# A change to a kernel

A Trainium2 kernel in Tile. Each change is traced through the code before it is run; then its result is given, and at the end why.

## The inputs

From the reference program:

~~~python
D_MODEL = 1024
BATCH = 1
SEQ = 2048
DEPTH = 1
DEC_BATCH = 1
DEC_SEQ = 4096
PAST_LEN = 128
HEAD_DIM = 64
MIX_W = D_MODEL
A_HEADS = 4
A_W = A_HEADS * HEAD_DIM
LORA = 64
B_HEADS = 4
B_W = B_HEADS * HEAD_DIM
DILATED_PAIRS = ((128, 1), (512, 4), (2048, 16))
C_HEADS = 8
C_KV_HEADS = 2
C_QW = C_HEADS * HEAD_DIM
C_KVW = C_KV_HEADS * HEAD_DIM
C_RADIUS = 128
ROPE_THETA = 10000.0
RMS_EPS = 1e-5
HEADNORM_EPS = 64e-5
NEG_INF = -1e30
SHIFT_SPLITS = (A_W, A_W, A_W, LORA, LORA, LORA, LORA)
TSHIFT_W = sum(SHIFT_SPLITS)
REST_SPLITS = (A_W, B_W, B_W, B_W, B_W, C_QW, C_KVW, C_KVW, C_QW)
IN_W = TSHIFT_W + sum(REST_SPLITS)
kernel_name = "hybrid_bidir_rwkv7_dilated_swa_encoder"
_drawn_inputs = setup_inputs
def setup_inputs(seed: int = 0) -> dict:
    key = jax.random.key(seed)
    ks = jax.random.split(key, 20)
    nrm = jax.random.normal
    f32 = jnp.float32
    return {
        "x_prompt": nrm(ks[0], (BATCH, SEQ, D_MODEL), f32),
        "x_sample": nrm(ks[1], (DEC_BATCH, DEC_SEQ, D_MODEL), f32),
        "norm_g": 1.0 + 0.1 * nrm(ks[2], (DEPTH, D_MODEL), f32),
        "w_in": nrm(ks[3], (DEPTH, D_MODEL, IN_W), f32) * D_MODEL ** -0.5,
        "tshift_mu": jax.random.uniform(ks[4], (DEPTH, TSHIFT_W), f32),
        "rwkv_w0": -2.0 + nrm(ks[5], (DEPTH, 2, A_W), f32),
        "rwkv_w2": 0.1 * nrm(ks[6], (DEPTH, 2, LORA, A_W), f32),
        "rwkv_a0": 0.5 * nrm(ks[7], (DEPTH, 2, A_W), f32),
        "rwkv_a2": 0.1 * nrm(ks[8], (DEPTH, 2, LORA, A_W), f32),
        "rwkv_k_k": 0.85 + 0.05 * nrm(ks[9], (DEPTH, A_W), f32),
        "rwkv_k_a": 1.0 + 0.05 * nrm(ks[10], (DEPTH, A_W), f32),
        "rwkv_r_k": 0.1 * nrm(ks[11], (DEPTH, A_HEADS, HEAD_DIM), f32),
        "ln_x_w": 1.0 + 0.1 * nrm(ks[12], (DEPTH, A_W), f32),
        "ln_x_b": 0.01 * nrm(ks[13], (DEPTH, A_W), f32),
        "attn_sink": 0.5 * nrm(ks[14], (DEPTH, C_HEADS), f32),
        "w_out": nrm(ks[15], (DEPTH, MIX_W, D_MODEL), f32) * MIX_W ** -0.5,
        "final_g": 1.0 + 0.1 * nrm(ks[16], (D_MODEL,), f32),
    }
def setup_inputs(seed=0):
    import zlib
    import numpy as np
    out = dict(_drawn_inputs(seed))
    spreads = {}
    factors = {'rwkv_w2': 2.828,
     'rwkv_k_k': 200.0,
     'rwkv_k_a': 2.923,
     'ln_x_b': 8.0,
     'attn_sink': 104.382}
    for name, (base, spread) in spreads.items():
        noise = np.random.default_rng([zlib.crc32(name.encode()), seed]).standard_normal(out[name].shape)
        drawn = base * np.exp(spread * noise) if base else spread * noise
        out[name] = __import__('jax').numpy.asarray(drawn.astype(out[name].dtype))
    for name, factor in factors.items():
        out[name] = (out[name] * factor).astype(out[name].dtype)
    return out
~~~

## The kernel

This version passes the check below. Parts that the changes do not touch are left out, as marked.

~~~python
import math
import concourse.bass as bass
import concourse.tile as tile
from concourse import mybir
from concourse.masks import make_identity
F32 = mybir.dt.float32
F32R = mybir.dt.float32r
F16 = mybir.dt.float16
I32 = mybir.dt.int32
AF = mybir.ActivationFunctionType
ALU = mybir.AluOpType
AX = mybir.AxisListType
PSUM = bass.MemoryType.PSUM
DRAM = bass.MemoryType.DRAM
D = 1024
NK = 8
BLK = 512
# ... lines 18 to 20 left out
def rotating(*engines):
    state = [0]
# ... lines 23 to 27 left out
def load_split(env, pool, psp, stage, src, ncol, fs, dest, gvec, extra=0, ptag="ps", done=None, quick=False):
    nc = env.nc
    ng = (ncol + 511) // 512
    for g in range(ng):
        c0, c1 = g * 512, min(ncol, g * 512 + 512)
        n = c1 - c0
        hi, lo = dest(g, n)
        w = stage()
        for half in range(2):
# ... lines 37 to 44 left out
        nc.vector.tensor_reduce(m1, mx, axis=AX.X, op=ALU.max, apply_absolute_value=True)
# ... lines 46 to 75 left out
def norm_xhat(env, sq, b, pool, psp, out, quick=False):
    nc = env.nc
    nm = f"{sq.n}{b}"
    tok = slice(b * BLK, (b + 1) * BLK)
    rs = pool.tile([128, BLK], F32, tag="rs", name=f"rs{nm}", bufs=1)
    xs = []
    acc = rs
    for k in range(NK):
        xs.append(env.xpool.tile([128, BLK], F32, tag="xt", name=f"xt{nm}{k}", bufs=8))
        env.dma().dma_start(xs[k], sq.xT[128 * k:128 * k + 128, tok]) if quick else \
            nc.sync.dma_start(xs[k], sq.xT[128 * k:128 * k + 128, tok])
        s = acc if k == 0 else pool.tile([128, BLK], F32, tag="tmp", name=f"sq{nm}{k}", bufs=6)
# ... lines 88 to 91 left out
    ps = psp.tile([128, BLK], F32, tag="ps", name=f"pss{nm}")
# ... lines 93 to 99 left out
    ps = psp.tile([128, BLK], F32, tag="ps", name=f"psr{nm}")
# ... lines 101 to 113 left out
def split_xhat(env, pool, xt, rs, k, nm, nx, out, place=None, later=False):
# ... lines 115 to 126 left out
def load_xhat(env, sq, b, pool, nx, n, xpool=None, place=None):
    nc = env.nc
    nm = f"{sq.n}{b}"
# ... lines 130 to 154 left out
    g0 = pool.tile([128, n], F32, tag="tmp", name="g0" + nm, bufs=env.ntmp)
    nc.scalar.activation(g0, ps, AF.Copy, scale=half)
    th = pool.tile([128, n], F32, tag="tmp", name="gth" + nm, bufs=env.ntmp)
    nc.scalar.activation(th, g0, AF.Tanh)
    nc.vector.scalar_tensor_tensor(out, th, 1.0, g0, op0=ALU.add, op1=ALU.mult)
def rope(env, pool, t1, t2, cos, sin, nm, out=None):
    nc = env.nc
    P, n = t1.shape
    m = [pool.tile([128, n], F32, tag="tmp", name=f"rp{i}{nm}", bufs=env.ntmp) for i in range(4)]
# ... lines 164 to 172 left out
def lora_weights(env, W, pool, psp):
# ... lines 174 to 177 left out
        w = pool.tile([128, 2, 256], F32, tag="tmp", name="lora" + n, bufs=env.ntmp)
# ... lines 179 to 183 left out
    pt = psp.tile([128, BLK], F32, tag="ps", name="lora_pt")
# ... lines 185 to 199 left out
    pb = psp.tile([128, BLK], F32, tag="ps", name="lora_pb")
# ... lines 201 to 206 left out
    env.ls, env.li = q[:, 1:3], q[:, 3:5]
    env.l2 = []
    sa = pool.tile([128, 1], F32, tag="lsa", name="lora_sa", bufs=1)
    nc.vector.tensor_copy(sa, pb[:, 1:2])
    for i, w in enumerate(ws):
        hi, lo = (pool.tile([128, 2, 256], F16, tag="tmp", name=f"l2{i}{x}", bufs=env.ntmp) for x in "hl")
        sc = sa if i else q[:, 0:1]
        nc.scalar.activation(hi, w, AF.Copy, scale=sc)
        nc.vector.scalar_tensor_tensor(lo, w, sc, hi, op0=ALU.mult, op1=ALU.subtract)
        env.l2.append([env.dp.tile([128, 2, 256], F16, name=f"l2d{i}{x}") for x in "hl"])
# ... lines 217 to 219 left out
def weight_factors(env, name, ncol):
    W = Env()
# ... lines 222 to 229 left out
def split_ahead(env, W, pool, psp):
    nc = env.nc
    def dest(g, n):
        hi = env.wbuf[:, 16384:20480].rearrange("p (k e) -> p k e", k=NK)
        return [t[:, :, :n] for t in (hi, pool.tile([128, NK, 512], F16, tag="wd", name=f"wd{g}{W.name}", bufs=1))]
    def done(g, hi, lo):
        n = hi.shape[2]
        W.dram.append([env.dp.tile([128, NK, n], F16, name=f"wdr{i}{g}{W.name}") for i in range(2)])
# ... lines 238 to 245 left out
    for g, dr in enumerate(W.dram):
        for t, d in zip((W.h, W.l), dr):
            env.nc.sync.dma_start(t[:, :, 512 * g:512 * g + d.shape[2]], d)
def stage1(env, seqs):
    nc, tc = env.nc, env.tc
    with tc.tile_pool(name="s1st", bufs=2, reuse_waits="tile") as st, \
            tc.tile_pool(name="s1x", bufs=8, reuse_waits="tile") as env.xpool, \
            tc.tile_pool(name="s1w", bufs=1, reuse_waits="tile") as wp, \
            tc.tile_pool(name="s1a", bufs=4, space=PSUM, reuse_waits="tile") as acc, \
            tc.tile_pool(name="s1b", bufs=4, space=PSUM, reuse_waits="tile") as psp:
        W = weight_factors(env, "w_a", COLS_A)
        W.h = wp.tile([128, NK, COLS_A], F16, name="wh_a")
        W.l = wp.tile([128, NK, COLS_A], F16, name="wl_a")
        env.WB, env.WC = weight_factors(env, "w_b", COLS_B), weight_factors(env, "w_c", COLS_C)
        with tc.tile_pool(name="s1", bufs=2, reuse_waits="tile") as pool, tc.tile_pool(name="s1o", bufs=1, reuse_waits="tile") as op:
# ... lines 261 to 275 left out
            N = len(blocks)
# ... lines 277 to 332 left out
def shift_a(env, sq, b, raw, pool, op, psp):
    nc = env.nc
    nm = f"{sq.n}{b}"
# ... lines 336 to 338 left out
    lh = op.tile([128, 2, BLK // RB, 2, RB], F16, tag="vtok", name="lh" + nm)
    lh = lh[:, 0], lh[:, 1]
    rw = op.tile([128, 16, 64], F32, tag="rw", name=f"rw{nm}")
    for e in (2, 3, 4, 5, 0, 1, 6, 7):
        t = pool.tile([128, BLK], F32, tag="tmp", name=f"sht{nm}{e}", bufs=6)
        nc.gpsimd.tensor_tensor(t, raw[:, e, 0:BLK], raw[:, e, 2:BLK + 2], ALU.add)
        u = pool.tile([128, BLK], F32, tag="tmp", name=f"shu{nm}{e}", bufs=6)
        nc.scalar.activation(u, raw[:, e, 1:BLK + 1], AF.Copy, scale=env.mu1[:, e:e + 1])
        d = v[:, e - 4] if e in (4, 5) else op.tile([128, BLK], F32, tag="sho", name=f"sho{nm}{e}", bufs=2)
        nc.vector.scalar_tensor_tensor(d, t, env.mu2[:, e:e + 1], u, op0=ALU.mult, op1=ALU.add)
        if e == 6:
            nc.scalar.activation(d, d, AF.Tanh)
        if e >= 6:
            nc.scalar.activation(lh[0][:, :, e - 6, :], r4(d), AF.Copy, scale=env.ls[:, e - 6:e - 5])
            nc.vector.scalar_tensor_tensor(lh[1][:, :, e - 6, :], r4(d), env.ls[:, e - 6:e - 5], lh[0][:, :, e - 6, :],
                                           op0=ALU.mult, op1=ALU.subtract)
        elif e not in (4, 5):
            nc.sync.dma_start(sq.RKX[b][:, e], d)
        if e in (2, 3):
            i = e - 2
            kr = op.tile([128, BLK], F32, tag=f"kr{i}", name=f"kr{nm}{i}")
            nc.vector.tensor_scalar(kr, d, env.kk[:, i:i + 1], None, op0=ALU.mult)
            krs.append(kr)
            s = rw.rearrange("p h o -> p (h o)")[:, BLK * i:BLK * i + BLK]
            nc.scalar.activation(s, kr, AF.Square)
            sqs.append(s)
    for dr in range(2):
# ... lines 366 to 368 left out
    pss = psp.tile([128, BLK], F32, tag="ps", name=f"kss{nm}")
# ... lines 370 to 378 left out
    nc.scalar.activation(rw, rn[:, 1].rearrange("p (h o) -> p h o", o=1).to_broadcast([128, 16, 64]), AF.Copy)
    vt = op.tile([128, 4, 256], F32, tag="vtok", name="vt" + nm)
    for t in range(4):
        ps = psp.tile([128, BLK], F32, tag="ps", name=f"vp{nm}{t}")
        for i in range(2):
            nc.tensor.transpose(ps[:, 128 * i:128 * i + 128], v[:, i, 128 * t:128 * t + 128], env.ident)
# ... lines 385 to 387 left out
    for i in range(2):
        ps = psp.tile([128, BLK], F32, tag="ps", name=f"kp{nm}{i}")
        for t in range(4):
            j = 4 * t + 2 * i
            nc.tensor.transpose(ps[:, 128 * t:128 * t + 128], rw[:, j:j + 2].rearrange("p h o -> p (h o)"), env.ident)
        nc.vector.scalar_tensor_tensor(krs[i], krs[i], -1.0, ps, op0=ALU.mult, op1=ALU.mult)
        nc.sync.dma_start(sq.RKX[b][:, 4 + i], krs[i])
CH = 64
RB = 128
RATIO = (7, 7, 1)
FIRST = 3
ATM = (0, 1)
THP = 0
ARP = 0
PRE = 3
NC = RB // CH
def rwkv_consts(env, pool):
# ... lines 405 to 413 stand in the diff
    nc.vector.tensor_scalar(h[:, 4:8], env.a0, 0.5, None, op0=ALU.mult)
    env.w0h, env.a0h = h[:, 0:4], h[:, 4:8]
    q = pool.tile([128, 4], F32, name="kaq")
    nc.vector.tensor_scalar(q[:, 0:2], env.ka, 0.5, None, op0=ALU.mult)
    nc.vector.tensor_scalar(q[:, 2:4], env.ka, -0.5, 1.0, op0=ALU.mult, op1=ALU.add)
    env.ka1, env.ka2 = q[:, 0:2], q[:, 2:4]
    env.rkb = []
    for hp in range(2):
        t = pool.tile([128, 2], F32, name=f"rkb{hp}")
        nc.vector.tensor_tensor(t, env.bones[:, 0:128:64], env.rk[:, hp:hp + 1].to_broadcast([128, 2]), ALU.mult)
        env.rkb.append(t)
    def const(name, shape, dt=F32):
        t = pool.tile(shape, dt, name=name + "_sb")
        nc.sync.dma_start(t, I[name])
        return t
    env.atm = const("atmask", [128, 2, 2, 128], F16)
    env.lvm = const("lvmask", [128, 2, 5, 64], F16)
# ... lines 431 to 436 stand in the diff
    nc.vector.memset(sm[:, 1, :, 63:64], 0.0)
    env.scanm = sm.rearrange("p d c t -> p d (c t)")
def rwkv_prep(env, sq, dr, b, P):
    nc = env.nc
    nm = f"{sq.n}{dr}{b}"
    ld = P.ld.tile([128, 6, RB], F32, tag=f"ld{dr}", name="ld" + nm)
    lr = P.ld.tile([128, 2, RB], F16, tag=f"lr{dr}", name="lr" + nm)
    nc.sync.dma_start(lr, sq.LH[dr][b * RB // BLK][:, b % (BLK // RB)])
    nc.sync.dma_start(ld, sq.RKX[b * RB // BLK][:, :, b * RB % BLK:b * RB % BLK + RB])
# ... lines 446 to 452 stand in the diff
        tmp = lambda t: P.tmp.tile([128, RB], F32, tag=f"tmp{dr}", name=t + n, bufs=6)
        r, k, kk = ld[:, hp], ld[:, 2 + hp], ld[:, 4 + hp]
        ar = P.out.tile([128, NC, 2, CH], F32, tag=f"ar{dr}{hp}", name="ar" + n, bufs=3)
        bk = P.out.tile([128, NC, 2, CH], F32, tag=f"bk{dr}{hp}", name="bk" + n, bufs=2)
        pw = P.ps.tile([128, BLK], F32, tag="big", name="pw" + n)
# ... lines 458 to 464 stand in the diff
        nc.scalar.activation(ta, pw[:, RB:2 * RB], AF.Tanh, scale=env.li[:, 1:2], bias=env.a0h[:, j:j + 1])
        (nc.gpsimd if THP else nc.vector).tensor_scalar(th, th, 1.0, None, op0=ALU.add)
        cs = tmp("cs")
        m = env.scanm[:, dr, :RB]
        if dr == 0:
            nc.vector.tensor_tensor_scan(cs, m, th, 0.0, op0=ALU.mult, op1=ALU.add)
        else:
            nc.vector.tensor_tensor_scan(cs[:, ::-1], m[:, ::-1], th[:, ::-1], 0.0, op0=ALU.mult, op1=ALU.add)
        yield
        e2 = P.tmp.tile([128, NC, CH + 1], F32, tag=f"e2{dr}", name="e2" + n)
        o = 1 - dr
        nc.gpsimd.memset(e2[:, :, CH * dr:CH * dr + 1], 1.0)
        incl, excl = e2[:, :, o:o + CH], e2[:, :, dr:dr + CH]
        nc.scalar.activation(incl, c3(cs), AF.Exp, scale=-0.5 * EXP_C)
        e3 = tmp("e3")
        nc.scalar.activation(e3, cs, AF.Exp, scale=0.5 * EXP_C)
# ... lines 481 to 492 stand in the diff
        G.AR.append(ar)
        G.BK.append(bk)
        yield
    G.rks = rks
    return G
def rwkv_bonus(env, sq, dr, b, G, P):
# ... lines 499 to 514 stand in the diff
    Q.BT = P.grp.tile([128, 2, 2, 128], F32, tag=f"bt{dr}", name="bt" + nm)
    Q.VZ = []
# ... lines 517 to 533 stand in the diff
        else:
# ... lines 535 to 542 stand in the diff
    inv = lambda n: P.pi.tile([128, 4, 128], F32, tag=f"inv{dr}", name=n + nm)
    u3 = lambda x: x.rearrange("p (o t) -> p o t", o=1).to_broadcast([128, 4, 128])
    TU = P.tmp.tile([128, 2, 4, 128], F16, tag=f"TU{dr}", name="TU" + nm, bufs=1)
    M0 = P.tmp.tile([128, 4, 128], F16, tag=f"R{dr}", name="M0" + nm, bufs=1)
    nc.gpsimd.tensor_tensor(M0, NH, u3(env.lvm0[:, dr]), ALU.mult)
    pz = inv("pz")
    nc.tensor.matmul(pz, env.id16, u3(env.id16), start=True, stop=False, skip_group_check=True)
    for u in range(4):
        nc.tensor.matmul(pz[:, u, :], M0[:, u, :], env.id16, start=False, stop=True, skip_group_check=True)
    nc.scalar.activation(TU[:, 0], pz, AF.Copy)
    nc.gpsimd.tensor_tensor(TU[:, 1], M0, u3(env.id16), ALU.add)
    pxv = P.ps.tile([128, 4, CH], F32, tag="big", name="pxv" + nm)
# ... lines 555 to 565 stand in the diff
        w = 1 << i
        runs = lambda t, o: t.rearrange("p u (n a w) -> p u n a w", a=2, w=w)[:, :, :, o // w, :]
        oT, oU = (0, w) if dr == 0 else (w, 0)
        z4 = inv(f"pz{i}").rearrange("p u t -> p (u t)")[:, 0:256].rearrange("p (u t) -> p u t", u=4)
        for u in range(4):
            nc.tensor.matmul(z4[:, u, :], NH[:, u, :], half_runs(TU[:, 0, u, :], oT, w), start=True, stop=True)
        Z = P.zz[dr][:, i - 1]
        nc.vector.tensor_tensor(runs(Z, oT), z4.rearrange("p u (n w) -> p u n w", w=w),
                                env.lvm[:, dr, i - 1].rearrange("p (o n w) -> p o n w", o=1, w=w).to_broadcast([128, 4, 64 // w, w]),
                                ALU.mult)
        if i == 5:
            for j in range(2):
                for x, o in ((0, oU), (1, oT)):
                    d = 64 * j + o
                    nc.gpsimd.tensor_copy(TC[half[j], x, :, o:o + 32], TU[half[j], x, :, d:d + 32])
# ... lines 581 to 586 left out
        if i < 5:
            tu = pair(TU, 4, 128, [[2 * w, 256 // w], [1, w]])
            nc.vector.tensor_tensor(tu, tu, pt.rearrange("p a u (n w) -> p a (u n) w", w=w), ALU.add)
        else:
            for j in range(2):
                nc.vector.tensor_tensor(pair(TC[half[j]], 4, 64, [[64, 4], [1, 32]]),
                                        pair(TU[half[j], :, :, half[j]], 4, 128, [[128, 4], [1, 32]]),
                                        pt[half[j], :, :, 32 * j:32 * j + 32], ALU.add)
        yield
        if i == 2:
            pt = P.ps.tile([128, 2, 2, 128], F32, tag="big", name="pT" + nm)
            for hp in range(2):
                for c in range(2):
                    nc.tensor.transpose(pt[:, hp, c, :], f1(G.BK[hp][:, c]), env.ident)
# ... lines 601 to 617 stand in the diff
    nc = env.nc
# ... lines 619 to 655 stand in the diff
    scaled, ready = [], []
    def scale():
        for sq, n, b in steps:
            G = yield from rwkv_prep(env, sq, dr, b, P)
            rwkv_bonus(env, sq, dr, b, G, P)
            scaled.append(G)
            yield
    def invert():
        for sq, n, b in steps:
            G = scaled.pop(0)
            Q = yield from rwkv_group(env, sq, dr, b, G, P)
            ready.append((G, Q))
            yield
    first, second = scale(), invert()
# ... lines 670 to 675 left out
            next(first, 0)
    busy = [False]
    S = None
    for sq, n, b in steps:
        while not ready:
            prepare()
            yield
# ... lines 683 to 690 stand in the diff
            rwkv_chunk(env, sq, dr, b, c, S, G, Q, yt, P)
            yield
            for _ in range(10):
# ... lines 694 to 703 stand in the diff
    while gens:
        for g in list(gens):
            for _ in range(g[1]):
                try:
                    next(g[0])
                except StopIteration:
                    gens.remove(g)
                    break
def rwkv_post_load(env, sq, dr, b, P):
    nc = env.nc
    nm = f"{sq.n}{b}"
# ... lines 715 to 730 stand in the diff
    h3 = lambda a: a.rearrange("p c (h v) -> p (c h) v", v=64)
    bc = lambda a: a.rearrange("p (h o) -> p h o", o=1).to_broadcast([128, 2 * NC, 64])
    rb = lambda a: a.rearrange("p (o e) -> p o e", o=1).to_broadcast([128, NC, 128])
    nc.gpsimd.tensor_tensor(yf, yf, yb, ALU.add)
    st = P.post.tile([128, 3, 2 * NC], F32, tag=f"st{dr}", name="st" + nm)
    nc.vector.tensor_reduce(st[:, 0], h3(yf), axis=AX.X, op=ALU.add)
    nc.vector.tensor_scalar(st[:, 0], st[:, 0], 1.0 / 64, None, op0=ALU.mult)
    nc.vector.tensor_tensor(h3(yf), h3(yf), bc(st[:, 0]), ALU.subtract)
    nc.scalar.activation(yb, yf, AF.Square)
# ... lines 740 to 746 stand in the diff
    nc.gpsimd.tensor_tensor(v, v, rb(env.lnb), ALU.add)
    nc.vector.tensor_tensor(yf, yf, v, ALU.add)
    ps = P.ps.tile([128, NC, 2, CH], F32, tag="big", name=f"rp{nm}")
    for c in range(NC):
        nc.tensor.transpose(ps[:, c].rearrange("p a t -> p (a t)"), yf[:, c], env.ident)
    g4 = ga.rearrange("p a (c t) -> p a c t", t=CH)
    nc.vector.tensor_tensor(g4, g4, ps.rearrange("p c a t -> p a c t"), ALU.mult)
    nc.sync.dma_start(sq.MIX[:, 0:2, b * RB:(b + 1) * RB], ga)
def stage_rwkv(env, seqs, other=()):
    nc, tc = env.nc, env.tc
    P = env.P = Env()
    with tc.tile_pool(name="rwc", bufs=1, reuse_waits="tile") as cpool, tc.tile_pool(name="rws", bufs=2, reuse_waits="tile") as P.state, \
            tc.tile_pool(name="rwld", bufs=1, reuse_waits="tile") as P.ld, \
            tc.tile_pool(name="rwo", bufs=2, reuse_waits="tile") as P.out, tc.tile_pool(name="rwg", bufs=2, reuse_waits="tile") as P.grp, \
            tc.tile_pool(name="rwt", bufs=2, reuse_waits="tile") as P.tmp, tc.tile_pool(name="rwp", bufs=1, reuse_waits="tile") as P.post, \
            tc.tile_pool(name="rwpb", bufs=2, space=PSUM, reuse_waits="tile") as P.ps, \
            tc.tile_pool(name="rwpi", bufs=1, space=PSUM, reuse_waits="tile") as P.pi, \
            tc.tile_pool(name="rwpc", bufs=1, space=PSUM, reuse_waits="tile") as P.pc:
# ... lines 765 to 769 left out
        env.lnw = cpool.tile([128, 128], F32, name="lnw_sb")
        env.lnb = cpool.tile([128, 128], F32, name="lnb_sb")
        for t, n in ((env.lnw, "lnw"), (env.lnb, "lnb")):
            for hp in range(2):
                nc.sync.dma_start(t[64 * hp:64 * hp + 64], env.I[n][:, 128 * hp:128 * hp + 128].to_broadcast([64, 128]))
        P.nn = []
        for i in range(4):
            P.nn.append([cpool.tile([128, 4, 128], F16, name=f"N{j}{i}_sb") for j in "HL"])
            for t in P.nn[-1]:
                nc.vector.memset(t.bitcast(F32), 0.0)
        P.nn = [P.nn[0:2], P.nn[2:4]]
        P.zz = [cpool.tile([128, 5, 4, 128], F16, name=f"Z{i}_sb") for i in range(2)]
# ... lines 782 to 787 left out
PB = 256
def c_project(env, seqs, W, pool, acc):
# ... lines 790 to 792 left out
    for n, (sq, b) in enumerate(steps):
        xh, xl = nxt
        nm = f"c{sq.n}{b}"
        tok = slice(b * PB, (b + 1) * PB)
        t = lambda tag, n_: pool.tile([128, PB], F32, tag=tag, name=n_ + nm, bufs=1)
# ... lines 798 to 803 left out
        for g in range(2):
            ts = []
            for half in range(2):
                ps = proj(2 * g + half)
                ts.append(t(f"t{half}", f"q{half}{g}"))
                nc.scalar.activation(ts[half], ps, AF.Copy, scale=W.f8[:, 0:1])
# ... lines 810 to 813 left out
        ps = proj(4)
# ... lines 815 to 817 left out
        for half, o in enumerate(rope(env, pool, t1[:64], t2[:64], cs[:64, 0], cs[:64, 1], "k" + nm)):
# ... lines 819 to 836 left out
def b_project(env, seqs, W, pool, acc):
# ... lines 838 to 840 left out
    for n, (sq, b) in enumerate(steps):
        xh, xl = nxt
        nm = f"b{sq.n}{b}"
# ... lines 844 to 850 left out
        for i in range(2):
            ts = []
            for half in range(2):
                ps = proj(2 * i + half)
                ts.append(pool.tile([128, PB], F32, tag=f"t{half}", name=f"q{i}{half}{nm}", bufs=1))
# ... lines 856 to 874 left out
def c_attend(env, sq, P):
# ... lines 876 to 881 left out
        nm = f"{sq.n}{b}"
# ... lines 883 to 926 left out
        ps = P.ps.tile([128, BLK], F32, tag="s", name=f"s{h}{u.nm}")
# ... lines 928 to 934 left out
    def turn(w, h):
        u = units[w]
        n = 128 * u.nk
        pp = P.pt.tile([128, BLK], F32, tag="t", name=f"ct{h}{u.nm}")
# ... lines 939 to 966 left out
    def finish(w):
# ... lines 968 to 973 left out
        pp = P.ps.tile([128, 4, 128], F32, tag="s", name=f"py{sq.n}{qt}")
# ... lines 975 to 982 left out
    env.ntmp = 4
# ... lines 984 to 991 left out
    T = sq.T
    nm = f"{sq.n}{h}"
# ... lines 994 to 1011 left out
def b_values(env, sq, h, br, d, P):
# ... lines 1013 to 1021 left out
    for run in runs:
        while run:
# ... lines 1024 to 1026 left out
            at = len(place)
# ... lines 1028 to 1039 left out
    nm = f"{sq.n}{h}{br}"
# ... lines 1041 to 1050 left out
        ps = P.ps.tile([128, 2, 256], F32, tag="s", name=f"bs{nm}{a}")
# ... lines 1052 to 1100 left out
    nm = f"{sq.n}{b}"
# ... lines 1102 to 1138 left out
        ps = psp.tile([128, BLK], F32, tag="s", name=f"bty{nm}{i}")
# ... lines 1140 to 1149 left out
    sq = seqs[n]
# ... lines 1151 to 1153 left out
    if (sq.n, 0) not in P.loads:
# ... lines 1155 to 1157 left out
        P.loads[sq.n, 0] = first, b_values(env, sq, 0, BORD[0], DILS[BORD[0]], P)
# ... lines 1159 to 1216 left out
def stage_attend(env, seqs):
    nc, tc = env.nc, env.tc
    P = Env()
    tmax = max(sq.T for sq in seqs)
    with tc.tile_pool(name="bx", bufs=1, reuse_waits="tile") as xp, tc.tile_pool(name="bv", bufs=2, reuse_waits="tile") as P.v, \
            tc.tile_pool(name="bc", bufs=1, reuse_waits="tile") as cp, tc.tile_pool(name="bs", bufs=2, reuse_waits="tile") as P.s, \
            tc.tile_pool(name="cx", bufs=1, reuse_waits="tile") as P.cx, tc.tile_pool(name="c2", bufs=2, reuse_waits="tile") as P.c2, \
            tc.tile_pool(name="cp", bufs=6, reuse_waits="tile") as P.cp, \
            tc.tile_pool(name="bo", bufs=3, reuse_waits="tile") as P.o, tc.tile_pool(name="bp", bufs=3, reuse_waits="tile") as P.p, \
            tc.tile_pool(name="cst", bufs=3, reuse_waits="tile") as P.cst, \
            tc.tile_pool(name="aps", bufs=3, space=PSUM, reuse_waits="tile") as P.ps, \
            tc.tile_pool(name="apt", bufs=2, space=PSUM, reuse_waits="tile") as P.pt, \
            tc.tile_pool(name="bpo", bufs=2, space=PSUM, reuse_waits="tile") as P.po, \
            tc.tile_pool(name="co", bufs=1, space=PSUM, reuse_waits="tile") as P.co:
        P.tmax, P.heads, P.loads = tmax, {}, {}
        P.qk = [xp.tile([128, tmax], F32R, name=f"b{t}_sb") for t in ("q", "kh", "kl")]
        env.bmask = cp.tile([128, 3, 256], F32, name="bmask_sb")
        nc.sync.dma_start(env.bmask, env.I["bmask"])
        env.band = cp.tile([128, 384], F32, name="band_sb")
        nc.sync.dma_start(env.band, env.I["band"])
        env.nsink = cp.tile([128, 8], F32, name="nsink_sb")
        nc.sync.dma_start(env.nsink, env.I["sink"].to_broadcast([128, 8]))
        nc.vector.tensor_scalar(env.nsink, env.nsink, -1.0, None, op0=ALU.mult)
        with tc.tile_pool(name="bca", bufs=1, reuse_waits="tile") as cmb:
# ... lines 1241 to 1245 left out
    nm = f"{sq.n}{b}"
# ... lines 1247 to 1254 left out
def out_block(env, sq, b, mh, ml, groups, P):
    nc = env.nc
    nm = f"{sq.n}{b}"
    for group in groups:
        xs, pss = {}, {}
        for t in group:
            xs[t] = P.ox.tile([128, D], F32, tag="x", name=f"x{nm}{t}")
# ... lines 1262 to 1278 left out
            sqr = P.ox.tile([128, D], F32, tag="sq", name=f"sq{nm}{t}", bufs=2)
# ... lines 1280 to 1286 left out
def stage_out(env, seqs):
    nc, tc = env.nc, env.tc
    P = Env()
    with tc.tile_pool(name="omx", bufs=1, reuse_waits="tile") as P.mx, tc.tile_pool(name="ox", bufs=4, reuse_waits="tile") as P.ox, \
            tc.tile_pool(name="ow", bufs=1, reuse_waits="tile") as wp, tc.tile_pool(name="om", bufs=2, reuse_waits="tile") as P.m, \
            tc.tile_pool(name="bcm", bufs=1, reuse_waits="tile") as cmb, \
            tc.tile_pool(name="ops", bufs=6, space=PSUM, reuse_waits="tile") as P.ps, tc.tile_pool(name="cps", bufs=2, space=PSUM, reuse_waits="tile") as cps:
        blocks = [(sq, b) for sq in seqs for b in range(sq.T // BLK)]
        P.wh = wp.tile([128, NK, D], F32R, name="woh")
        P.wl = wp.tile([128, NK, D], F32R, name="wol")
        P.fg = wp.tile([128, D], F32, name="fg_sb")
        loads = out_load(env, *blocks[0], P)
        for i, k in enumerate(OUT_K):
            w = P.ox.tile([128, D], F32, tag="x", name=f"wo{k}")
            nc.sync.dma_start(w, env.I["w_o"][128 * k:128 * k + 128])
            nc.scalar.activation(P.wh[:, k], w, AF.Copy)
            nc.vector.tensor_tensor(P.wl[:, k], w, P.wh[:, k].bitcast(F32), ALU.subtract)
# ... lines 1304 to 1306 left out
        nc.sync.dma_start(P.fg, env.I["fg"].to_broadcast([128, D]))
        ahead = 3
        for n, (sq, b) in enumerate(blocks):
# ... lines 1310 to 1317 left out
        self.n, self.T, self.xT, self.x, self.y = n, T, xT, x, y
def setup(tc, ctx, I, seqs):
    env = Env()
    nc = tc.nc
    env.nc, env.tc, env.I = nc, tc, I
    env.dma = rotating(nc.sync, nc.scalar)
    env.ntmp = 6
    cp = env.cp = ctx.enter_context(tc.tile_pool(name="const", bufs=1))
    dp = env.dp = ctx.enter_context(tc.tile_pool(name="dram", bufs=1, space=DRAM))
    def const(name, shape, src):
        t = cp.tile(shape, F32, name=name)
        nc.sync.dma_start(t, src)
        return t
    env.ident = const("ident_sb", [128, 128], I["ident"])
    env.bones = const("bones_sb", [128, 128], I["bones"])
    env.ones = cp.tile([128, 128], F32, name="ones_sb")
    nc.vector.memset(env.ones, 1.0)
    env.mhalf = cp.tile([128, 16], F32, name="mhalf_sb")
    nc.vector.memset(env.mhalf, -0.5)
    pv = const("pv_sb", [128, 30], I["pv"])
    env.normg, env.mu = pv[:, 0:8], pv[:, 8:16]
    env.w0, env.a0, env.kk, env.ka, env.rk = pv[:, 16:20], pv[:, 20:24], pv[:, 24:26], pv[:, 26:28], pv[:, 28:30]
    env.mu1 = cp.tile([128, 8], F32, name="mu1_sb")
    nc.vector.tensor_scalar(env.mu1, env.mu, -1.0, 1.0, op0=ALU.mult, op1=ALU.add)
    env.mu2 = cp.tile([128, 8], F32, name="mu2_sb")
    nc.vector.tensor_scalar(env.mu2, env.mu, 0.5, None, op0=ALU.mult)
    for sq in seqs:
        T, nb, n = sq.T, sq.T // BLK, sq.n
        sq.half_done = set()
        sq.RS = dp.tile([1, T], F32, name="RS" + n)
        sq.RKX = [dp.tile([128, 6, BLK], F32, name=f"RKX{n}{b}") for b in range(nb)]
        sq.LH = [[dp.tile([128, BLK // RB, 2, RB], F16, name=f"LH{n}{d}{b}") for b in range(nb)] for d in range(2)]
        sq.VT = dp.tile([T, 256], F32, name="VT" + n)
        sq.VB = dp.tile([T, 256], F32, name="VB" + n)
        sq.GA = [dp.tile([128, 2, BLK], F32, name=f"GA{n}{b}") for b in range(nb)]
# ... lines 1353 to 1359 stand in the diff
        sq.VC = dp.tile([T, 128], F32, name="VC" + n)
        sq.GC = dp.tile([128, 4, T], F32, name="GC" + n)
        sq.MIX = dp.tile([128, 8, T], F32, name="MIX" + n)
    return env
def host_inputs(inputs):
    import numpy as np
    f = lambda a: np.ascontiguousarray(np.asarray(a))
    out = {}
    W = f(inputs["w_in"])[0]
# ... lines 1369 to 1385 left out
    out["pv"] = f(np.concatenate([cols(inputs["norm_g"]), cols(inputs["tshift_mu"]), cols(inputs["rwkv_w0"]),
                                  cols(inputs["rwkv_a0"]), cols(inputs["rwkv_k_k"]), cols(inputs["rwkv_k_a"]),
                                  cols(inputs["rwkv_r_k"])], axis=1))
# ... lines 1389 to 1394 left out
    rows = r(0, 512)
    for g in range(4):
        rows += r(512 + 64 * g, 64) + r(512 + 64 * (g + 4), 64)
    out["w_o"] = f(wo[rows])
    out["ident"] = np.eye(128, dtype=np.float32)
    bo = np.zeros((128, 128), np.float32)
    bo[:64, :64] = bo[64:, 64:] = 1
    out["bones"] = bo
    tmax = max(inputs["x_prompt"].shape[1], inputs["x_sample"].shape[1])
    inv = (10000.0 ** (-np.arange(0, 64, 2) / 64)).astype(np.float32)
    ang = (np.arange(tmax, dtype=np.float32)[:, None] * inv[None]).astype(np.float32)
    ang = ang.astype(np.float64)
    cs = np.stack([np.cos(ang), np.sin(ang)]).astype(np.float32)
    out["cossin"] = f(np.tile(cs.transpose(2, 0, 1), (4, 1, 1)))
    p = np.arange(64)
    lt, le = p[:, None] < p[None, :], p[:, None] <= p[None, :]
    atm = np.zeros((128, 2, 2, 128), np.float16)
# ... lines 1412 to 1418 stand in the diff
        w = 1 << i
        m = ((p[:, None] // (2 * w)) == (p[None, :] // (2 * w))) & ((p[:, None] // w) % 2 == 1) & ((p[None, :] // w) % 2 == 0)
        lv[:, 0, i], lv[:, 1, i] = np.tile(m, (2, 1)), np.tile(m.T, (2, 1))
    lvb = np.zeros((128, 2, 6, 128), np.float16)
    lvb[:64, :, :, :64], lvb[64:, :, :, 64:] = lv[:64], lv[64:]
    lvc = np.zeros((128, 2, 5, 64), np.float16)
    p = np.arange(128)
# ... lines 1426 to 1430 left out
    j = np.arange(384)[None] - np.arange(128)[:, None]
    out["band"] = np.where((j >= 0) & (j <= 256), 0, 1e30).astype(np.float32)
    j = np.arange(256)[None] - np.arange(128)[:, None]
    out["bmask"] = f(np.stack([np.where(np.abs(j - o) <= 64, 0, 1e30) for o in (0, 64, 128)], axis=1).astype(np.float32))
    return out
def trunk(tc, I, outs, lens):
    from contextlib import ExitStack
    with ExitStack() as ctx:
        seqs = [Seq(n, T, I["xT_" + n], I["x_" + n], y) for n, T, y in zip("ps", lens, outs)]
        env = setup(tc, ctx, I, seqs)
        with tc.tile_pool(name="wbuf", bufs=1, reuse_waits="tile") as wp:
            env.wbuf = wp.tile([128, 2 * NK * COLS_C], F16, name="wbuf")
# ... lines 1443 to 1445 left out
            with tc.tile_pool(name="pacc", bufs=2, space=PSUM, reuse_waits="tile") as acc, \
                    tc.tile_pool(name="proj", bufs=1, reuse_waits="tile") as pool:
# ... lines 1448 to 1450 left out
def kernel(**inputs):
    import numpy as np
# ... lines 1453 to 1458 left out
    outs = [nc.dram_tensor("out_" + n, (T, D), F32, kind="ExternalOutput").ap() for n, T in zip("ps", lens)]
# ... lines 1460 to 1462 left out
    return tuple(np.asarray(r.results[0]["out_" + n])[None] for n in "ps")
~~~

## The check

Each version is built for the chip and then run in the instruction-level simulator with its race detector on. The run must end, and the outputs must be finite and agree with the reference within bounds. A version can fail by a data race, a semaphore race, a deadlock, NaN or inf, wrong values, a read of memory that it has not written, or a refusal by the build. The simulator fills memory that was never written with NaN and refuses most reads of bytes that still belong to an earlier tile. Tile gives a tile its slot at its first write; tiles of one tag take their slots in the order in which the code first writes them, while other ready work may be reordered; a deadlock over slots is found when the kernel is built.

## Change 1, to the kernel above

~~~diff
--- before.py
+++ after.py
@@ -405,9 +405,11 @@
     nc, I = env.nc, env.I
     l2 = []
     for i, d in enumerate(env.l2):
-        l2.append([pool.tile([128, 2, 256], F16, name=f"l2s{i}{x}") for x in "hl"])
-        for t, x in zip(l2[-1], d):
-            nc.sync.dma_start(t, x)
+        hi, lo = (pool.tile([128, 2, 256], F16, name=f"l2s{i}{x}") for x in "hl")
+        l2.append((hi, lo))
+        nc.sync.dma_start(hi, d[0])
+        nc.vector.memset(lo[64:], 0.0)
+        nc.sync.dma_start(lo[:64], d[1][:64])
     env.l2 = l2
     h = pool.tile([128, 8], F32, name="w0a0h")
     nc.vector.tensor_scalar(h[:, 0:4], env.w0, 0.5, None, op0=ALU.mult)
@@ -431,6 +433,8 @@
     env.lvm0 = const("lvmask0", [128, 2, 128], F16)
     env.id16 = pool.tile([128, 128], F16, name="id16_sb")
     nc.vector.tensor_copy(env.id16, env.ident)
+    env.nid16 = pool.tile([128, 128], F16, name="nid16_sb")
+    nc.vector.tensor_scalar(env.nid16, env.ident, -1.0, None, op0=ALU.mult)
     sm = pool.tile([128, 2, NC, 64], F32, name="scanm")
     nc.vector.memset(sm, 1.0)
     nc.vector.memset(sm[:, 0, :, 0:1], 0.0)
@@ -446,7 +450,7 @@
     G = Env()
     G.AR, G.BK, rks = [], [], []
     G.dec = P.out.tile([128, 2, NC], F32, tag=f"dec{dr}", name="dec" + nm, bufs=3)
-    G.bon = P.out.tile([128, NC, 2], F32, tag=f"bon{dr}", name="bon" + nm, bufs=3)
+    G.bon = P.out.tile([128, 4], F32, tag=f"bon{dr}", name="bon" + nm, bufs=3)
     c3 = lambda x: x.rearrange("p (c t) -> p c t", t=CH)
     for hp in range(2):
         n = f"{nm}{hp}"
@@ -458,7 +462,7 @@
         for i in range(2):
             hi, lo = (x[:, dr, 128 * hp:128 * hp + 128] for x in env.l2[i])
             nc.tensor.matmul(pw[:, RB * i:RB * i + RB], hi, lr[:, i], start=True, stop=False)
-            nc.tensor.matmul(pw[:, RB * i:RB * i + RB], lo[:64], lr[:64, i], start=False, stop=True)
+            nc.tensor.matmul(pw[:, RB * i:RB * i + RB], lo, lr[:, i], start=False, stop=True)
         th, ta = tmp("th"), tmp("ta")
         j = 2 * dr + hp
         nc.scalar.activation(th, pw[:, :RB], AF.Tanh, scale=env.li[:, 0:1], bias=env.w0h[:, j:j + 1])
@@ -481,12 +485,12 @@
         nc.scalar.activation(G.dec[:, hp, :], e2[:, :, CH * o], AF.Copy)
         q = tmp("q")
         nc.scalar.activation(q, ta, AF.Identity, scale=env.ka1[:, hp:hp + 1], bias=env.ka2[:, hp:hp + 1])
-        (nc.gpsimd if ARP else nc.vector).tensor_tensor(ar[:, :, hp, :], c3(kk), excl, ALU.mult)
-        nc.gpsimd.tensor_tensor(ar[:, :, 1 - hp, :], c3(r), incl, ALU.mult)
+        (nc.gpsimd if ARP else nc.vector).tensor_tensor(ar[:, :, 1 - hp, :], c3(kk), excl, ALU.mult)
+        nc.gpsimd.tensor_tensor(ar[:, :, hp, :], c3(r), incl, ALU.mult)
         nc.vector.tensor_tensor(q, k, q, ALU.mult)
         nc.vector.scalar_tensor_tensor(ta, ta, 1.0, kk, op0=ALU.add, op1=ALU.mult)
-        nc.vector.scalar_tensor_tensor(bk[:, :, hp, :], c3(ta), -0.5, c3(e3), op0=ALU.mult, op1=ALU.mult)
-        nc.vector.tensor_tensor(bk[:, :, 1 - hp, :], c3(q), c3(e3), ALU.mult)
+        nc.vector.scalar_tensor_tensor(bk[:, :, 1 - hp, :], c3(ta), -0.5, c3(e3), op0=ALU.mult, op1=ALU.mult)
+        nc.vector.tensor_tensor(bk[:, :, hp, :], c3(q), c3(e3), ALU.mult)
         rk = P.tmp.tile([128, RB], F32, tag=f"rk{dr}", name="rk" + n, bufs=2)
         nc.gpsimd.tensor_tensor(rk, q, r, ALU.mult)
         rks.append(rk)
@@ -499,16 +503,16 @@
     nc = env.nc
     ps = P.ps.tile([128, BLK], F32, tag="big", name=f"pbon{sq.n}{dr}{b}")
     for hp in range(2):
-        for c in range(NC):
-            nc.tensor.matmul(ps[64 * hp:64 * hp + 64, 2 * c:2 * c + 2], G.rks[hp][:, CH * c:CH * c + CH], env.rkb[hp],
-                             start=True, stop=True)
-    nc.scalar.activation(G.bon.rearrange("p c h -> p (c h)"), ps[:, 0:2 * NC], AF.Copy)
+        nc.tensor.matmul(ps[:, 2 * hp:2 * hp + 2], G.rks[hp], env.rkb[hp], start=True, stop=True)
+    nc.scalar.activation(G.bon, ps[:, 0:4], AF.Copy)
+    nc.sync.dma_start(sq.BON[dr][b], G.bon)
 def half_runs(x, o, w):
     return x.rearrange("p (n a w) -> p n a w", a=2, w=w)[:, :, o // w, :]
 def rwkv_group(env, sq, dr, b, G, P):
     nc = env.nc
     nm = f"{sq.n}{dr}{b}"
     half = [slice(0, 64), slice(64, 128)]
+    at_half = [half[1], half[0]]
     Q = Env()
     f1 = lambda x: x.rearrange("p a t -> p (a t)")
     NH, NL = P.nn[dr][b % 2]
@@ -517,17 +521,17 @@
     for hp in range(2):
         vz = P.grp.tile([128, 2, 2, CH], F32, tag=f"vz{dr}{hp}", name=f"vz{hp}{nm}")
         t0 = b * RB
-        nc.sync.dma_start(vz[half[1 - hp]].rearrange("p c h v -> p c (h v)"),
+        nc.sync.dma_start(vz[half[hp]].rearrange("p c h v -> p c (h v)"),
                           sq.VT[t0:t0 + 2 * CH, 128 * hp:128 * hp + 128].rearrange("(c p) e -> p c e", p=CH))
         Q.VZ.append(vz)
-    at = Q.AT = P.grp.tile([128, 2, 2, 2, 128], F32, tag=f"at{dr}", name="at" + nm)
-    pa = [P.ps.tile([128, 2, 2, 128], F32, tag="big", name=f"pA{h}{nm}") for h in range(2)]
+    at = Q.AT = P.grp.tile([128, 2, 2, 4, 64], F32, tag=f"at{dr}", name="at" + nm)
+    pa = [P.ps.tile([128, 2, 4, 64], F32, tag="big", name=f"pA{h}{nm}") for h in range(2)]
     for hp in range(2):
         for c in range(2):
             for h in range(2):
-                nc.tensor.matmul(pa[h][:, hp, c, :], f1(G.BK[hp][half[h], c]), f1(G.AR[hp][half[h], c]), start=True, stop=True)
+                nc.tensor.matmul(pa[h][:, c, 1 - hp::2, :], f1(G.BK[hp][half[h], c]), f1(G.AR[hp][half[h], c]), start=True, stop=True)
     for h in range(2):
-        mask = env.atm[:, dr].rearrange("p (a o) t -> p a o t", o=1).to_broadcast([128, 2, 2, 128])
+        mask = env.atm[:, dr].rearrange("p (o a) t -> p o (a t)", o=1).to_broadcast([128, 2, 256]).rearrange("p c (k t) -> p c k t", k=4)
         if h in ATM:
             nc.scalar.activation(at[:, h], pa[h], AF.Copy)
             nc.gpsimd.tensor_tensor(at[:, h], at[:, h], mask, ALU.mult)
@@ -535,8 +539,8 @@
             nc.vector.tensor_tensor(at[:, h], pa[h], mask, ALU.mult)
     u4 = lambda x: x.rearrange("p (h c) t -> p h c t", c=2)
     for hp in range(2):
-        rows = half[hp]
-        src = at[rows, :, hp, :, rows]
+        rows = at_half[hp]
+        src = at[rows, :, :, 2 - hp, :]
         nc.scalar.activation(u4(NH[rows, :, rows]), src, AF.Copy)
         nc.gpsimd.tensor_tensor(u4(NL[rows, :, rows]), src, u4(NH[rows, :, rows]), ALU.subtract)
     yield
@@ -555,11 +559,13 @@
     for h in range(2):
         for c in range(2):
             for hp in range(2):
-                kr = half[1 - hp]
-                nc.tensor.matmul(pxv[half[hp], 2 * h + c, :], at[kr, h, hp, c, half[hp]], Q.VZ[hp][kr, c, h, :],
+                kr = half[hp]
+                nc.tensor.matmul(pxv[at_half[hp], 2 * h + c, :], at[kr, h, c, 2 - hp, :], Q.VZ[hp][kr, c, h, :],
                                  start=True, stop=True)
     Q.XV = P.grp.tile([128, 4, CH], F32, tag=f"xv{dr}", name="xv" + nm)
     nc.scalar.activation(Q.XV, pxv, AF.Copy)
+    for hp in range(2):
+        nc.gpsimd.memset(at[half[hp], :, :, 2 - hp, :], 0.0)
     yield
     TC = P.tmp.tile([128, 2, 4, CH], F16, tag=f"TC{dr}", name="TC" + nm, bufs=1)
     for i in range(1, 6):
@@ -601,17 +607,19 @@
             nc.scalar.activation(Q.BT, pt, AF.Copy)
             yield
     pr = inv("pr").rearrange("p u t -> p (u t)").rearrange("p (a u t) -> p a u t", a=2, u=4)
+    nc.tensor.matmul(pr[:, 0].rearrange("p u t -> p (u t)"), env.nid16, TC[:, 0].rearrange("p u t -> p (u t)"),
+                     start=True, stop=False, skip_group_check=True)
     for u in range(4):
         for i, n_ in enumerate((NH, NL)):
-            nc.tensor.matmul(pr[:, 0, u, :], n_[:, u, :], TC[:, 0, u, :], start=(i == 0), stop=(i == 1))
-    R = P.tmp.tile([128, 4, 128], F16, tag=f"R{dr}", name="R" + nm, bufs=1)
-    nc.vector.tensor_tensor(R[:, :, 0:64], pr[:, 0], TC[:, 0], ALU.subtract)
+            nc.tensor.matmul(pr[:, 0, u, :], n_[:, u, :], TC[:, 0, u, :], start=False, stop=(i == 1), skip_group_check=True)
+    R = M0
+    nc.vector.tensor_copy(R[half[0], :, half[0]], pr[half[0], 0])
+    nc.scalar.activation(R[half[1], :, half[1]], pr[half[1], 0], AF.Copy)
     yield
     for u in range(4):
-        for rows in half:
-            nc.tensor.matmul(pr[rows, 1, u, :], R[rows, u, 0:64], TC[rows, 1, u, :], start=True, stop=True)
-    Q.U = P.grp.tile([128, 4, CH], F32, tag=f"U{dr}", name="U" + nm)
-    nc.vector.scalar_tensor_tensor(Q.U, TC[:, 1], 2.0, pr[:, 1], op0=ALU.mult, op1=ALU.add)
+        nc.tensor.matmul(pr[:, 1, u, :], R[:, u, :], TC[:, 1, u, :], start=True, stop=True, skip_group_check=True)
+    for rows, i in ((half[0], 0), (half[1], 1)):
+        nc.vector.scalar_tensor_tensor(at[rows, :, :, 1 + i, :].rearrange("p h c t -> p (h c) t"), TC[rows, 1], 2.0, pr[rows, 1], op0=ALU.mult, op1=ALU.add)
     yield
     return Q
 def rwkv_chunk(env, sq, dr, b, c, S, G, Q, yt, P):
@@ -619,37 +627,34 @@
     nm = f"{sq.n}{dr}{b}_{c}"
     half = [slice(0, 64), slice(64, 128)]
     f1 = lambda x: x.rearrange("p a t -> p (a t)")
+    S, A = S
     pch = P.pc.tile([128, 4, 128], F32, tag=f"ch{dr}", name="pch" + nm)
-    px, ps, pp, py = pch[:, 0], pch[:, 1], pch[:, 2].rearrange("p (a v) -> p a v", a=2), pch[:, 3]
+    pxy, ps, pp = pch[:, 0:2], pch[:, 2], pch[:, 3].rearrange("p (a v) -> p a v", a=2)
     for hp in range(2):
-        nc.tensor.matmul(px[half[hp]], G.AR[hp][:, c, hp, :], S[:, hp, :], start=True, stop=True)
-    S2 = P.state.tile([128, 2, 128], F32, tag=f"D{dr}", name="D" + nm)
+        nc.tensor.matmul(pxy[:, hp], f1(G.AR[hp][:, c]), S[:, hp, :], start=True, stop=False, skip_group_check=True)
+    xs = P.tmp.tile([128, 2, 64], F32, tag=f"xs{dr}", name="xs" + nm)
     for hp in range(2):
-        nc.scalar.activation(S2[:, hp], S[:, hp], AF.Copy, scale=G.dec[:, hp, c:c + 1])
-    xs = P.tmp.tile([128, 2, 64], F32, tag=f"xs{dr}", name="xs" + nm)
-    nc.vector.tensor_tensor(xs, px.rearrange("p (h v) -> p h v", v=64), Q.XV[:, c::2, :], ALU.add)
+        rows = half[1 - hp]
+        nc.vector.tensor_tensor(xs[rows], pxy[rows, hp].rearrange("p (h v) -> p h v", v=64), Q.XV[rows, c::2, :], ALU.add)
+    for h in range(2):
+        nc.tensor.matmul(ps[:, 64 * h:64 * h + 64], f1(Q.AT[:, h, c, 1:3, :]), xs[:, h, :], start=True, stop=True, skip_group_check=True)
+    nc.vector.tensor_copy(f1(Q.VZ[0][half[1], c]), ps[half[1]])
+    nc.scalar.activation(f1(Q.VZ[1][half[0], c]), ps[half[0]], AF.Copy)
+    for hp in range(2):
+        for h in range(2):
+            nc.tensor.matmul(pp[half[h], hp], Q.BT[:, hp, c, half[h]], Q.VZ[hp][:, c, h, :], start=True, stop=True,
+                             skip_group_check=True)
     for h in range(2):
         for hp in range(2):
-            nc.tensor.matmul(ps[half[hp], 64 * h:64 * h + 64], Q.U[half[hp], 2 * h + c, :], xs[half[hp], h, :],
-                             start=True, stop=True)
-    nc.vector.tensor_copy(f1(Q.VZ[0][half[0], c]), ps[half[0]])
-    nc.scalar.activation(f1(Q.VZ[1][half[1], c]), ps[half[1]], AF.Copy)
-    for hp in range(2):
-        nc.tensor.matmul(py[half[hp], 0:128], G.AR[hp][:, c, 1 - hp, :], S[:, hp, :], start=True, stop=False,
-                         skip_group_check=True)
-    for h in range(2):
-        for hp in range(2):
-            nc.tensor.matmul(py[half[hp], 64 * h:64 * h + 64], Q.AT[:, h, hp, c, half[1 - hp]], Q.VZ[hp][:, c, h, :],
+            nc.tensor.matmul(pxy[half[hp], hp, 64 * h:64 * h + 64], Q.AT[:, h, c, 3 * hp, :], Q.VZ[hp][:, c, h, :],
                              start=False, stop=(h == 1), skip_group_check=True)
-    for hp in range(2):
-        for h in range(2):
-            nc.tensor.matmul(pp[half[h], hp], Q.BT[:, hp, c, half[h]], Q.VZ[hp][:, c, h, :], start=True, stop=True)
     for h in range(2):
         d = slice(64 * h, 64 * h + 64)
-        for hp in range(2):
-            nc.vector.scalar_tensor_tensor(S[half[h], hp, d], pp[half[h], hp], G.dec[half[h], hp, c:c + 1], S2[half[h], hp, d],
-                                           op0=ALU.mult, op1=ALU.add)
-    nc.scalar.activation(yt[:, c, :], py[:, 0:128], AF.Copy)
+        nc.vector.tensor_tensor(A[half[h], :, d], pp[half[h]], S[half[h], :, d], ALU.add)
+    for hp in range(2):
+        nc.scalar.activation(S[:, hp], A[:, hp], AF.Copy, scale=G.dec[:, hp, c:c + 1])
+    for hp in range(2):
+        nc.scalar.activation(yt[half[hp], c, :], pxy[half[hp], hp], AF.Copy)
 def rwkv_chain(env, seqs, dr, P):
     nc = env.nc
     steps = [(sq, n, n if dr == 0 else sq.T // RB - 1 - n) for sq in seqs for n in range(sq.T // RB)]
@@ -683,8 +688,9 @@
         G, Q = ready.pop(0)
         nm = f"{sq.n}{dr}{b}"
         if n == 0:
-            S = P.state.tile([128, 2, 128], F32, tag=f"S{dr}", name=f"S{sq.n}{dr}")
-            nc.vector.memset(S, 0.0)
+            S = [P.state.tile([128, 2, 128], F32, tag=f"{x}{dr}", name=f"{x}{sq.n}{dr}") for x in "SA"]
+            for x in S:
+                nc.vector.memset(x, 0.0)
         yt = P.out.tile([128, NC, 128], F32, tag=f"yt{dr}", name="yt" + nm)
         pre = rwkv_post_load(env, sq, dr, b, P) if b in sq.half_done else None
         for c in ((0, 1) if dr == 0 else (1, 0)):
@@ -694,10 +700,9 @@
                 prepare()
                 yield
         if b in sq.half_done:
-            rwkv_post(env, sq, dr, b, yt, G.bon, pre or rwkv_post_load(env, sq, dr, b, P), P)
+            rwkv_post(env, sq, dr, b, yt, pre or rwkv_post_load(env, sq, dr, b, P), P)
         else:
             nc.sync.dma_start(sq.Y[b], yt)
-            nc.sync.dma_start(sq.BON[b], G.bon)
             sq.half_done.add(b)
 def run_all(gens, steps=None):
     gens = list(zip(gens, steps or [1] * 9))
@@ -715,16 +720,18 @@
     t0 = b * RB
     yf = P.post.tile([128, NC, 128], F32, tag=f"yf{dr}", name="yf" + nm)
     v = P.post.tile([128, NC, 128], F32, tag=f"v{dr}", name="pv" + nm)
-    bo = P.post.tile([128, 2 * NC], F32, tag=f"bo{dr}", name="bo" + nm)
+    bo = P.post.tile([128, 2, NC, 2], F32, tag=f"bo{dr}", name="bo" + nm)
     ga = P.post.tile([128, 2, RB], F32, tag=f"ga{dr}", name="ga" + nm)
     nc.sync.dma_start(yf, sq.Y[b])
     for hp in range(2):
         nc.sync.dma_start(v[64 * hp:64 * hp + 64],
                           sq.VT[t0:t0 + RB, 128 * hp:128 * hp + 128].rearrange("(c p) e -> p c e", p=CH))
-    nc.sync.dma_start(bo, sq.BON[b].rearrange("p c h -> p (c h)"))
+    for d in range(2):
+        for hp in range(2):
+            nc.sync.dma_start(bo[64 * hp:64 * hp + 64, d], sq.BON[d][b][:, 2 * hp:2 * hp + 2].rearrange("(c p) h -> p c h", p=CH))
     nc.sync.dma_start(ga, sq.GA[b * RB // BLK][:, :, b * RB % BLK:b * RB % BLK + RB])
     return yf, v, bo, ga
-def rwkv_post(env, sq, dr, b, yb, bon, pre, P):
+def rwkv_post(env, sq, dr, b, yb, pre, P):
     nc = env.nc
     nm = f"{sq.n}{b}"
     yf, v, bo, ga = pre
@@ -740,7 +747,9 @@
     nc.vector.tensor_reduce(st[:, 1], h3(yb), axis=AX.X, op=ALU.add)
     nc.vector.tensor_scalar(st[:, 1], st[:, 1], 1.0 / 64, 64e-5, op0=ALU.mult, op1=ALU.add)
     nc.gpsimd.tensor_tensor(st[:, 2], st[:, 1], env.mhalf[:, 0:2 * NC], ALU.pow)
-    nc.gpsimd.tensor_tensor(bo, bo, bon.rearrange("p c h -> p (c h)"), ALU.add)
+    bo = [bo[:, d].rearrange("p c h -> p (c h)") for d in range(2)]
+    nc.gpsimd.tensor_tensor(bo[0], bo[0], bo[1], ALU.add)
+    bo = bo[0]
     nc.vector.tensor_tensor(h3(yf), h3(yf), bc(st[:, 2]), ALU.mult)
     nc.gpsimd.tensor_tensor(h3(v), h3(v), bc(bo), ALU.mult)
     nc.vector.tensor_tensor(yf, yf, rb(env.lnw), ALU.mult)
@@ -1353,7 +1362,7 @@
         sq.GB = dp.tile([128, 2, T], F32, name="GB" + n)
         sq.QKB = dp.tile([2, 4, 2, 32, T], F32, name="QKB" + n)
         sq.Y = [dp.tile([128, NC, 128], F32, name=f"Y{n}{b}") for b in range(T // RB)]
-        sq.BON = [dp.tile([128, NC, 2], F32, name=f"BON{n}{b}") for b in range(T // RB)]
+        sq.BON = [[dp.tile([128, 4], F32, name=f"BON{n}{d}{b}") for b in range(T // RB)] for d in range(2)]
         sq.OB = [[dp.tile([T, 66], F32, name=f"OB{n}{i}{h}") for h in range(4)] for i in range(3)]
         sq.QC = dp.tile([8, 2, 32, T], F32, name="QC" + n)
         sq.KC = dp.tile([2, 2, 32, T], F32, name="KC" + n)
@@ -1412,7 +1421,7 @@
     for d in range(2):
         a, c = (lt, le) if d == 0 else (lt.T, le.T)
         for hp in range(2):
-            atm[:, d, hp] = np.tile(np.concatenate([a, c] if hp == 0 else [c, a], axis=1), (2, 1))
+            atm[:, d, hp] = np.tile(np.concatenate([c, a] if hp == 0 else [a, c], axis=1), (2, 1))
     out["atmask"] = atm
     lv = np.zeros((128, 2, 6, 64), np.float32)
     for i in range(6):
~~~

### Trace

1. Hunks in order.
   - rwkv_consts: `lo` is split into `memset(lo[64:], 0.0)` and a half DMA. New constant `nid16` = -ident.
   - rwkv_prep: `G.bon` becomes [128,4]. The second lora matmul contracts 128 rows. `ar` and `bk` swap their inner index.
   - rwkv_bonus: one matmul per hp, plus a DMA to `sq.BON[dr][b]`.
   - rwkv_group: `at_half` is added, `vz` loads into the other half, `at` becomes [128,2,2,4,64], and `pa` is written at `1 - hp::2`. The mask view changes, and the sources for `NH`/`NL` are slot `2 - hp`. `pxv` operands change, and a memset on `at` is added. `pr` gains a leading matmul with `nid16`, `R = M0`, and U is stored in `at` slots 1 and 2.
   - rwkv_chunk: `pxy`, `ps`, `pp` share `pch`. State is the pair S, A, and the matmul order changes.
   - rwkv_chain, rwkv_post and its load, setup: S/A pair, `bon` through DRAM for both directions.
   - host_inputs: `atmask` halves swap.

2. Lora. Does `lo` have written rows 64..127? The memset covers 64:128 and the DMA 0:64, so every row is written before `nc.tensor.matmul(..., lo, lr[:, i], ...)`. The rows that are zero add zero, given finite `lr`, which the first matmul also reads in full. Same sum as before.

3. Bonus. `G.rks[hp]` is [128 channels, 128 tokens], so `ps[:, 2*hp:2*hp+2]` has token rows 0..127 and two heads. The reload `"(c p) h -> p c h"` with p=64 puts token 64c+p at partition 64hp+p, column c, head h. That is the old [p, c, h] layout. Each direction writes its own `BON[dr][b]`; post adds d=0 and d=1. Are both written before the load? The load runs only where `b in sq.half_done`, set after the other direction's chunks, whose bonus DMA was issued earlier. The current direction's bonus ran in `scale()` before its group became ready. Order holds in code, and the framework tracks the DRAM tile.

4. Layout of `ar` and `bk`, with A = kk*excl, R = r*incl, B = the ta term and K = the q term.
   - hp=0: `ar[:, :, 1]`=A0, `ar[:, :, 0]`=R0; `bk[:, :, 1]`=B0, `bk[:, :, 0]`=K0.
   - hp=1: `ar[..0]`=A1, `ar[..1]`=R1; `bk[..0]`=B1, `bk[..1]`=K1.
   
   So output rows of the `pa` product are K0 in 0..63 and B0 in 64..127 for hp=0, and B1 in 0..63 and K1 in 64..127 for hp=1.

5. Which slots receive these? `pa[h][:, c, 1 - hp::2, :]`.
   - hp=0: start 1, step 2, slots 1 and 3: slot 1 = R0, slot 3 = A0.
   - hp=1: start 0, slots 0 and 2: slot 0 = A1, slot 2 = R1.
   
   Each write is [128,2,64], 128 columns as in the moving operand. All four slots are filled, so nothing is unwritten, and `pa` is 2*4*64*4 = 2048 bytes, one bank.

6. Which slots do the consumers take? `src = at[rows, :, :, 2 - hp, :]` with `rows = at_half[hp]`.
   - hp=0: rows 64..127, slot 2. From step 5 slot 2 is hp=1's product, rows 64..127 = K1, columns R1. The wanted value is B0·A0, which stands in slot 3.
   - hp=1: rows 0..63, slot 1 = K0·R0; the wanted B1·A1 is in slot 0.
   
   Does the mask compensate? Host: hp 0 gives `[c, a]`, hp 1 `[a, c]`, so slots are inclusive, strict, strict, inclusive. That fits R0, A1, A0, R1 in slots 0..3. It gives R0 and R1 the strict mask and A0 and A1 the inclusive one. No compensation.

7. Other readers. `pxv` for hp=0 takes rows 0..63 of slot 2 = B1·R1, instead of K0·A0. The output matmul takes slot `3 * hp`: slot 0 (A1) for hp=0, slot 3 (A0) for hp=1. Every use is of the other pair's data. This is certain, from block 0 on, in both directions.

8. Finite or not? `NH` now holds K·R under a strict triangle, 64 by 64. B and A are built from the head-normalised kk, so their products are small; K and R are not normalised. Estimate: projections have about unit variance, the shift leaves about 0.5, and the factor 1+(a-1)*k_a with k_a near 2.9 has mean square near 0.5. A sum over 64 channels gives entry variance near 9, less the decay of roughly 0.8 to 0.9 per step. The inverse of a unit triangular matrix with such entries grows by about 8 per step in variance. After 16 steps the standard deviation is near 8^8 = 1.7e7, past 65504, the F16 maximum.

9. Where would that land? `TU` and `Z` are F16. At i=3 and i=4 the `nc.vector.tensor_tensor(tu, tu, pt..., ALU.add)` and the Z product write such values, giving inf, and later matmuls multiply inf with the structural zeros, giving NaN. Even if a cast clamped, U of order 1e5 feeds `at` slots 1 and 2, then VZ, S, and the next chunk's xs. At 32 chunks for T=2048 and 64 for T=4096, the recurrence leaves fp32 range.

10. `R = M0`: are M0's off-diagonal blocks zero? `lvmask0` comes from a block-diagonal `lvb`, its shipping line being left out; the shape and build of `lvb` point that way. The diagonal blocks are rewritten, ordered after M0's readers by tile tracking. The added memset on `at` hits rows `half[hp]`, slot `2 - hp`; U goes to rows 0..63 slot 1 and rows 64..127 slot 2. Those regions are disjoint and together fill slots 1:3.

11. PSUM bits in rwkv_chunk. `pch` is 4*128*4 = 2048 bytes, one bank. `pxy[:, hp]` opens with start=True, stop=False. Then `ps` with start=True writes all 128 partitions, and `pp` too. The PSUM page states that a first_mm matmul clears the bits over the whole bank in the written quadrants. The later `start=False` matmuls into `pxy[half[hp], hp, ...]` find clear bits and overwrite, so R·S is lost from y. Two h halves use disjoint columns, so each overwrites once. This is a second certain fault, finite in kind. The old code opened `py` after `ps` and finished it before `pp`.

12. Ordering of S: the scale `S[:, hp] = A[:, hp]*dec` reads A after the vector add; the off-diagonal blocks of A stay zero from the memset. Operands: the Vector add takes one PSUM input (`pp`) and one SBUF input, legal. Vector writes into `at` are SBUF. GpSimd touches only `at`. No build refusal is seen; space falls by U, D and the R tile's reuse.

13. Weighing. Slot mismatch of steps 5 to 7 is met first, in the first group, and is certain; the cleared bits of step 11 come later, in the first chunk. Both spoil results. The magnitude estimate makes the first appear as F16 overflow inside the inversion before any output exists, so non-finite values are the forecast, with finite wrong values as the alternative.

Verdict before the run: it produces NaN or inf (chance of passing: 2 in 100).

### Result

The version produced NaN or inf.

~~~text
NonfiniteError: TUp00_7102 has 9 nonfinite elements, 0.10986328125%
~~~

## Trying a fix

Steps 5 to 9 found it: `1 - hp::2` puts K·R where `NH` expects B·A, and the inversion overflows F16 in `TUp00_7102`, the `TU` of sequence p, direction 0, block 0. Step 11's cleared bits in `pch` are mended with it; 9 of 8192 elements are nonfinite.

~~~diff
--- before.py
+++ after.py
@@ -530,5 +530,5 @@
         for c in range(2):
             for h in range(2):
-                nc.tensor.matmul(pa[h][:, c, 1 - hp::2, :], f1(G.BK[hp][half[h], c]), f1(G.AR[hp][half[h], c]), start=True, stop=True)
+                nc.tensor.matmul(pa[h][:, c, hp::2, :], f1(G.BK[hp][half[h], c]), f1(G.AR[hp][half[h], c]), start=True, stop=True)
     for h in range(2):
         mask = env.atm[:, dr].rearrange("p (o a) t -> p o (a t)", o=1).to_broadcast([128, 2, 256]).rearrange("p c (k t) -> p c k t", k=4)
@@ -632,5 +632,5 @@
     pxy, ps, pp = pch[:, 0:2], pch[:, 2], pch[:, 3].rearrange("p (a v) -> p a v", a=2)
     for hp in range(2):
-        nc.tensor.matmul(pxy[:, hp], f1(G.AR[hp][:, c]), S[:, hp, :], start=True, stop=False, skip_group_check=True)
+        nc.tensor.matmul(pxy[:, hp], f1(G.AR[hp][:, c]), S[:, hp, :], start=True, stop=True, skip_group_check=True)
     xs = P.tmp.tile([128, 2, 64], F32, tag=f"xs{dr}", name="xs" + nm)
     for hp in range(2):
@@ -645,4 +645,7 @@
             nc.tensor.matmul(pp[half[h], hp], Q.BT[:, hp, c, half[h]], Q.VZ[hp][:, c, h, :], start=True, stop=True,
                              skip_group_check=True)
+    for hp in range(2):
+        nc.tensor.matmul(pxy[half[hp], hp], G.AR[hp][:, c, hp, :], S[:, hp, :], start=True, stop=False,
+                         skip_group_check=True)
     for h in range(2):
         for hp in range(2):
~~~

With `hp::2` the slots hold R0, A1, A0, R1, as the mask, `NH`, `pxv` and slot `3 * hp` expect. Reopening R·S after `pp` sets the bits that the y matmuls add to, in separate quadrants for the two pairs, before S is rewritten. No tile or bank is added. The remaining risk is a further fault behind the overflow, in the bonus reload or the reused `M0`; both were recounted and look right. Chance of passing: 88 in 100.

The patched version passed the check.

The pass confirms that the three hunks together cure the version; it was not run on a chip. `hp::2` mends the slots, and the second `R·S` product, issued after `pp`, closes what step 11 found. Only the first hunk feeds `TU` in block 0, so by the code it is the one that removed the reported values; that the second fault needed a mend too follows from the rule on the written-bits, not from a run. Given up is part of the merged product: two more matmuls per chunk compute `R·S` again, now only for y. By that rule another mend is possible: a start only on the first matmul into `pch` of each chunk, since `pxy`, `ps` and `pp` use disjoint columns. It would keep the merged product.

## Why change 1 failed

The deciding rule is the code's own indexing: a slot must mean the same product to its writer, to the host mask and to every reader. Before the change the pair index `hp` of `pa[h][:, hp, c, :]` kept the pairs apart.

The second rule is from the Trainium skill's page on PSUM: a start clears the written-bits of the whole bank in the quadrants it writes, and a later matmul without start overwrites there. The earlier kernel opened `py` after `ps` and finished it before `pp`.

A chip would compute with the same wrong operands, so its outputs would be wrong too; this was not run on a chip.

The trace in hindsight. Steps 5 to 7 decided it, and their slots recount correctly.
Step 12 is false twice. "GpSimd touches only `at`": it also writes, among others, `ar`, `M0` and `NL`, none of them PSUM. "space falls by U, D and the R tile's reuse": M0 and R already shared tag `R{dr}` with one buffer, and A replaces D at equal size, so of these three only U saves space.
Steps 8 and 9 guess the magnitude and levels; the result confirms non-finite values in block 0's TU, not the level. Step 10 rested partly on the left-out `lvmask0` line. The printed lines give a firmer ground: the tiles of `P.nn` are set to zero and `NH` is written only at `NH[rows, :, rows]`, so M0's off-diagonal blocks are zero for any finite mask.
Step 11's second fault is real by the PSUM page: the starts of `ps` and `pp` clear the bits of open `pxy`. The patched version lacks it, since it opens y's group anew after them. The failing run stopped earlier and the passing run had all three hunks, so neither shows that fault by itself.

To carry over. When a change interleaves two products in one tile by a strided slot index, write out the slot contents for each pair and match them against the mask order and every reader's slot; when it also merges PSUM groups in one bank, list each start that writes the group's quadrants between its opening and its last accumulation.
